# A change to a kernel

A Trainium2 kernel in Tile. Each change is traced through the code before it is run; then its result is given, and at the end why.

## The inputs

From the reference program:

~~~python
D_MODEL = 1024
BATCH = 1
SEQ = 512
DEPTH = 1
SB_HEADS = 16
SB_HEAD_DIM = 64
SB_WIDTH = SB_HEADS * SB_HEAD_DIM
RET_HEADS = 4
RET_QK_DIM = 256
RET_V_DIM = 2 * RET_QK_DIM
RET_QK_WIDTH = RET_HEADS * RET_QK_DIM
RET_V_WIDTH = RET_HEADS * RET_V_DIM
N_BRANCH = 2
BLOCK = 128
D_FF = -(-8 * D_MODEL // (3 * 256)) * 256
ROPE_BASE = 10000.0
EPS = 1e-6
N_MOD = 6
IN_SPLITS = (SB_WIDTH, 2 * SB_WIDTH, 3 * SB_WIDTH,
             3 * SB_WIDTH + RET_QK_WIDTH,
             3 * SB_WIDTH + 2 * RET_QK_WIDTH,
             3 * SB_WIDTH + 2 * RET_QK_WIDTH + RET_V_WIDTH,
             3 * SB_WIDTH + 2 * RET_QK_WIDTH + 2 * RET_V_WIDTH)
IN_WIDTH = 3 * SB_WIDTH + 2 * RET_QK_WIDTH + 2 * RET_V_WIDTH + N_BRANCH * D_MODEL
kernel_name = 'hybrid_stickbreaking_retention_block'
_drawn_inputs = setup_inputs
def setup_inputs(seed: int = 0) -> dict:
    key = jax.random.key(seed)
    ks = jax.random.split(key, 14)
    def nrm(k, shape, fan_in):
        return jax.random.normal(k, shape, jnp.float32) * (fan_in ** -0.5)
    x = jax.random.normal(ks[0], (BATCH, SEQ, D_MODEL), jnp.float32)
    c = jax.random.normal(ks[1], (BATCH, D_MODEL), jnp.float32)
    w_ada = nrm(ks[2], (DEPTH, D_MODEL, N_MOD * D_MODEL), D_MODEL)
    b_ada = 0.02 * jax.random.normal(ks[3], (DEPTH, N_MOD * D_MODEL), jnp.float32)
    g_norm1 = 1.0 + 0.02 * jax.random.normal(ks[4], (DEPTH, D_MODEL), jnp.float32)
    w_in = nrm(ks[5], (DEPTH, D_MODEL, IN_WIDTH), D_MODEL)
    b_branch = 0.02 * jax.random.normal(ks[6], (DEPTH, N_BRANCH * D_MODEL), jnp.float32)
    w_proj_sb = nrm(ks[7], (DEPTH, SB_WIDTH, D_MODEL), SB_WIDTH)
    w_proj_ret = nrm(ks[8], (DEPTH, RET_V_WIDTH, D_MODEL), RET_V_WIDTH)
    w_out = nrm(ks[9], (DEPTH, D_MODEL, D_MODEL), D_MODEL)
    g_norm2 = 1.0 + 0.02 * jax.random.normal(ks[10], (DEPTH, D_MODEL), jnp.float32)
    w_ffn_in = nrm(ks[11], (DEPTH, D_MODEL, 2 * D_FF), D_MODEL)
    w_ffn_out = nrm(ks[12], (DEPTH, D_FF, D_MODEL), D_FF)
    g_final = 1.0 + 0.02 * jax.random.normal(ks[13], (D_MODEL,), jnp.float32)
    return {'x': x, 'c': c, 'w_ada': w_ada, 'b_ada': b_ada, 'g_norm1': g_norm1,
            'w_in': w_in, 'b_branch': b_branch, 'w_proj_sb': w_proj_sb,
            'w_proj_ret': w_proj_ret, 'w_out': w_out, 'g_norm2': g_norm2,
            'w_ffn_in': w_ffn_in, 'w_ffn_out': w_ffn_out, 'g_final': g_final}
def setup_inputs(seed=0):
    import zlib
    import numpy as np
    out = dict(_drawn_inputs(seed))
    spreads = {}
    factors = {'g_norm1': 4.474, 'b_branch': 8.0, 'g_norm2': 4.448, 'g_final': 2.784}
    for name, (base, spread) in spreads.items():
        noise = np.random.default_rng([zlib.crc32(name.encode()), seed]).standard_normal(out[name].shape)
        drawn = base * np.exp(spread * noise) if base else spread * noise
        out[name] = jnp.asarray(drawn.astype(out[name].dtype))
    for name, factor in factors.items():
        out[name] = (out[name] * factor).astype(out[name].dtype)
    return out
~~~

## The kernel

This version passes the check below. Parts that the changes do not touch are left out, as marked.

~~~python
from contextlib import ExitStack
import numpy as np
import concourse.bacc as _bacc
import concourse.bass as bass
import concourse.tile as tile
from concourse import mybir
from concourse._compat import with_exitstack
from concourse.bass_utils import run_bass_kernel_spmd
F32 = mybir.dt.float32
F32R = mybir.dt.float32r
I32 = mybir.dt.int32
AF = mybir.ActivationFunctionType
# ... lines 13 to 15 left out
P = 128
D = 1024
S = 512
# ... lines 19 to 22 left out
RK = 256
# ... lines 24 to 27 left out
WCOLS = 1024
C_Q, C_K, C_V = 0, 1024, 2048
C_RQ, C_RK, C_RV, C_RG, C_BR = 3072, 4096, 5120, 7168, 9216
PE_SHIFT = (0,)
FF_CHUNKS = ((0, 1), (1, 2), (3, 2), (5, 2), (7, 2), (9, 2))
def weight_plan():
    plan = []
    def add(key, src, r0, nk, cols):
        plan.append((key, src, r0, nk, cols))
    def rng(a, n):
        return [(a, n)]
    for kt in range(KT):
        add(("start", kt), "w_in", kt * P, 1, [(C_RQ, 256), (C_RK, 256), (C_RV, 512)])
    groups = [(("vg", h), (C_RV + h * RV, C_RG + h * RV)) for h in range(1, RH)] + [("sv", (C_V, C_V + 512))]
    for name, cols in groups:
        for half in range(2):
            for c in range(2):
                for piece in range(2):
                    add((name, half, c, piece), "w_in", half * 512 + piece * 256, 2, rng(cols[c], 512))
    for p in range(8):
        add(("sq", p), "w_in", 0, 8, rng(C_Q + p * P, P))
        add(("sk", p), "w_in", 0, 8, rng(C_K + p * P, P))
    for h in range(RH):
        if h:
            for half in range(2):
                for c, at in enumerate((C_RQ, C_RK)):
                    add(("qk", h, half, c), "w_in", half * 512, 4, rng(at + h * RK, RK))
        else:
            for part in range(4):
                add(("rg", 0, part), "w_in", part * 256, 2, rng(C_RG, 512))
        for i in range(4):
# ... lines 59 to 64 stand in the diff
        add(("wo", i), "w_out", 0, 8, rng(i * P, P))
    for p in range(NF // 2):
        for half, c in ((0, 0), (0, 1), (1, 1), (1, 0)):
            add(("ff", p, half, c), "w_ffn_in", half * 512, 4, rng(c * DFF + p * 256, 256))
    for c, (p0, n) in enumerate(FF_CHUNKS):
        for i in range(4):
            add(("fo", c, i), "w_ffn_out", p0 * 256, 2 * n, rng(i * 256, 256))
    return plan
BUFS = dict(raw=3, araw=2, whi=4, wlo=4, h=8, q=8, v=4, s=8, qp=2, o=8, t=7, ps=4, z=3, av=1, sm=12)
PLAN = weight_plan()
WIDX = {e[0]: n for n, e in enumerate(PLAN)}
ADA = (
    [(j, 8 + j) for j in range(8)]
    + [(16 + 2 * i, 17 + 2 * i) for i in range(4)]
# ... lines 79 to 81 left out
SM_BADA, SM_G1, SM_G2, SM_GF, SM_BB, SM_C, SM_N = 0, 48, 56, 64, 72, 88, 96
GEO = ((0, 0, 0, 512), (1, 0, 128, 384), (2, 0, 256, 256), (2, 256, 384, 128))
# ... lines 84 to 87 left out
def kernel_body(
# ... lines 89 to 91 left out
    wp: bass.AP,
# ... lines 93 to 96 left out
):
    nc = tc.nc
    cpool = ctx.enter_context(tc.tile_pool(name="cpool", bufs=1))
    wpool = ctx.enter_context(tc.tile_pool(name="wpool", bufs=1))
    apool = ctx.enter_context(tc.tile_pool(name="apool", bufs=1))
    pspool = ctx.enter_context(tc.tile_pool(name="pspool", bufs=8, space=PSUM))
    dpool = ctx.enter_context(tc.tile_pool(name="dpool", bufs=1, space=DRAM))
    uid = [0]
    def nm(s):
        uid[0] += 1
        return f"{s}_{uid[0]}"
    def ps():
        return pspool.tile([P, S], F32, tag="ps", bufs=BUFS["ps"], name=nm("ps"))
    def psa():
        return pspool.tile([P, S], F32, tag="av", bufs=BUFS["av"], name=nm("av"))
    def psz():
        return pspool.tile([P, S], F32, tag="z", bufs=BUFS["z"], name=nm("z"))
    def pair(tag):
        return apool.tile([P, 2, S], F32R, tag=tag, bufs=BUFS[tag], name=nm(tag))
    def tmp():
        return apool.tile([P, S], F32, tag="t", bufs=BUFS["t"], name=nm("t"))
    def otile():
        return apool.tile([P, S], F32, tag="o", bufs=BUFS["o"], name=nm("o"))
    def small(n, dt=F32):
        return cpool.tile([P, n], dt, tag=f"sm{n}{dt}", bufs=BUFS["sm"], name=nm("sm"))
# ... lines 122 to 125 left out
    def table(src):
        t = wpool.tile([P, WCOLS], F32, tag="wlo", bufs=BUFS["wlo"], name=nm("table"))
        nc.sync.dma_start(t[:, : src.shape[1]], src)
        return t
    sm = cpool.tile([P, SM_N], F32, name="sm")
    cact = wpool.tile([P, D], F32, tag="whi", bufs=BUFS["whi"], name="cact")
    nc.sync.dma_start(sm, smalls)
    xpairs = [apool.tile([P, 2 * S], F32, tag="q", bufs=BUFS["q"], name=nm("x")) for _ in range(KT // 2)]
# ... lines 134 to 149 left out
    ccol, g1b = mod[:, 0:KT], mod[:, KT : 2 * KT]
    negones = cpool.tile([P, P], F32R, name="negones")
    nc.vector.tensor_scalar_mul(negones, ones, -1.0)
    def load_raw(src, n, tag="raw"):
        raw = wpool.tile([P, WCOLS], F32, tag=tag, bufs=BUFS[tag], name=nm(tag))
        nc.sync.dma_start(raw[:, :n], src[:, :n])
        return raw
    def split(dst_hi, dst_lo, src, scale=1.0, eng=None):
        nc.scalar.activation(dst_hi, src, AF.Copy, scale=scale)
        if isinstance(scale, float) and scale == 1.0:
            return (eng or nc.vector).tensor_sub(dst_lo, src, f(dst_hi))
        return nc.vector.scalar_tensor_tensor(
            dst_lo, src, scale, f(dst_hi), op0=ALU.mult, op1=ALU.subtract
# ... lines 163 to 169 stand in the diff
        n = nk * nc_cols
# ... lines 171 to 177 stand in the diff
        return nc.tensor.matmul(o, lhs, rhs, start=start, stop=stop, skip_group_check=True).ins
    def mm3(o, lh, ll, rh, rl, start, stop):
        mm(o, lh, rh, start, False)
        mm(o, lh, rl, False, False)
        mm(o, ll, rh, False, stop)
    def gemm(o, w, acts, start=True, stop=True, t0=0, t1=S, ks=None):
        hi, lo = w
        n = len(acts)
        for k in ks or range(n):
            a = acts[k]
            ah, al = a if isinstance(a, tuple) else (a[:, 0, :], a[:, 1, :])
            mm3(o, hi[:, k, :], lo[:, k, :], ah[:, t0:t1], al[:, t0:t1],
                start and k == 0, stop and k == n - 1)
            if k == 2 and due:
                due.pop()()
    def ada_raw(n, tag):
        raws = []
        for half in range(2):
            raw = (apool if tag == "s" else wpool).tile([P, D], F32, tag=tag, bufs=BUFS[tag], name=nm(tag))
            nc.sync.dma_start(raw, wada[2 * n + half])
            raws.append(raw)
        return raws
    def ada(n, raws):
        pair_cols = []
        for raw, c in zip(raws, ADA[n]):
            col = small(1)
            nc.vector.scalar_tensor_tensor(
                raw, raw, 1.0, cact, op0=ALU.mult, op1=ALU.mult, accum_out=col
            )
            nc.vector.tensor_add(mod[:, c : c + 1], col, sm[:, SM_BADA + c : SM_BADA + c + 1])
            pair_cols.append(mod[:, c : c + 1])
        return pair_cols
    def gain(scale, g):
        a = small(1)
        nc.vector.scalar_tensor_tensor(a, scale, 1.0, g, op0=ALU.add, op1=ALU.mult)
        return a
    def sumsq(x, acc, eng=None):
        sq = tmp()[:, : x.shape[-1]]
        nc.scalar.activation(sq, x, AF.Square)
        if acc is None:
            return sq
        (eng or nc.vector).tensor_add(acc, acc, sq)
        return acc
    def colsum(o, sq, first=True, last=True):
        for b in range(4):
            mm(o[:, b : b + 1], sq[:, b * P : (b + 1) * P], ones[:, 0:1],
               first and b == 0, last and b == 3)
    def rsqrt(v):
        y, t, w = (small(4)[:, : v.shape[-1]] for _ in range(3))
# ... lines 227 to 229 left out
        nc.vector.tensor_scalar(
            y.bitcast(I32), y.bitcast(I32), -1, 0x5F1FFFF9, op0=ALU.mult, op1=ALU.add
# ... lines 232 to 238 left out
        nc.vector.tensor_scalar(t, w, 0.375, -1.25, op0=ALU.mult, op1=ALU.add)
        nc.vector.tensor_mul(t, t, w)
        nc.vector.scalar_tensor_tensor(y, t, 1.875, y, op0=ALU.add, op1=ALU.mult)
        return y, -k
    def rsqrt_act(v):
        y, t, w = (small(4)[:, : v.shape[-1]] for _ in range(3))
# ... lines 245 to 248 left out
        nc.vector.scalar_tensor_tensor(y, t, 1.5, y, op0=ALU.add, op1=ALU.mult)
        return y, 1.0
    HALVES = (slice(0, 256), slice(256, 512))
    def rsqrt_rows(o, out):
        both = tmp()
        y, t = both[:, 0:256], both[:, 256:512]
        nc.scalar.activation(t, o, AF.Ln, scale=1.0 / D, bias=eps)
        nc.scalar.activation(y, t, AF.Exp, scale=-0.5)
        nc.vector.scalar_tensor_tensor(t, y, -0.5 / D, y, op0=ALU.mult, op1=ALU.mult)
        nc.vector.scalar_tensor_tensor(t, o, D * EPS, t, op0=ALU.add, op1=ALU.mult)
        nc.vector.scalar_tensor_tensor(out, t, 1.5, y, op0=ALU.add, op1=ALU.mult)
    def sigmoid_tables():
        return tc.keep_in_program_order(nc.scalar.preload_act_table_set("sigmoid_and_others"))
    def ln_exp_tables():
        return tc.keep_in_program_order(
            nc.scalar.preload_act_table_set("natural_log_exp_and_others")
        )
    last_diag = [None]
    def bcast(yc, o=None):
        y, cst = yc
        o = o or psz()
        for b in range(4):
            dg = cpool.tile([P, P], F32, tag="diag", bufs=3, name=nm("diag"))
# ... lines 272 to 276 left out
    def rms(o, n):
        v = small(4)
        nc.vector.tensor_scalar(v, o[:, 0:4], 1.0 / n, EPS, op0=ALU.mult, op1=ALU.add)
        return rsqrt_act(v)
    def modulated(x, r, a, sh):
        xn = tmp()
        nc.vector.tensor_mul(xn, x, r)
        nc.scalar.activation(xn, xn, AF.Identity, bias=sh, scale=a)
        h = pair("h")
        split(h[:, 0, :], h[:, 1, :], xn)
        return h
    def ada_load(n):
        res = {}
        for half in (1, 0) if n == 0 else (0, 1):
            raw = apool.tile([P, D], F32, tag="s", bufs=BUFS["s"], name=nm("sraw"))
            nc.sync.dma_start(raw, wada[2 * n + half])
            res[half] = raw
        return res
    def start_weight(kt):
        raw = load_raw(wp[WIDX[("start", kt)]], WCOLS)
        hi = wpool.tile([P, WCOLS], F32R, tag="whi", bufs=BUFS["whi"], name=nm("whi"))
        lo = wpool.tile([P, WCOLS], F32R, tag="wlo", bufs=BUFS["wlo"], name=nm("wlo"))
        return raw, hi, lo
    raws, wts = {}, {}
    for kt in range(2):
        raws[kt] = ada_load(kt)
        wts[kt] = start_weight(kt)
    nc.sync.dma_start(con[:, P:], consts[:, P:NCON])
    cols_, mods, ts, hs = {}, {}, {}, []
    def dot(n, half):
        col = small(1)
        raw = raws[n][half]
        nc.vector.scalar_tensor_tensor(
            raw, raw, 1.0, cact, op0=ALU.mult, op1=ALU.mult, accum_out=col
        )
        cols_[n, half] = col
    def dot_pe(n):
        o = ps()
# ... lines 315 to 318 left out
    def mod_shift(n):
        sh = shifts[:, n : n + 1] if n else small(1)
        b = SM_BADA + n
        nc.scalar.activation(sh, cols_[n, 0], AF.Identity, bias=sm[:, b : b + 1])
        mods[n, 0] = sh
    def mod_gain(n):
        a = small(1)
        nc.scalar.activation(a, cols_[n, 1], AF.Identity, bias=g1b[:, n : n + 1],
                             scale=sm[:, SM_G1 + n : SM_G1 + n + 1])
        mods[n, 1] = a
    def w_hi(n):
        raw, hi, _ = wts[n]
        nc.scalar.activation(hi, raw, AF.Copy)
    def w_lo(n):
        raw, hi, lo = wts[n]
# ... lines 334 to 340 left out
    def h_hi(n, hv=ALL):
        if n == len(hs):
            hs.append(pair("h"))
        nc.scalar.activation(hs[n][:, 0, hv], ts[n][:, hv], AF.Identity, bias=mods[n, 0])
    def h_lo(n):
        nc.vector.scalar_tensor_tensor(
            hs[n][:, 1, :], ts[n], mods[n, 0], f(hs[n][:, 0, :]), op0=ALU.add, op1=ALU.subtract
        )
    with tc.manual_schedule(engines={nc.vector.engine, nc.scalar.engine, nc.tensor.engine}):
        nc.scalar.preload_act_table_set("natural_log_exp_and_others")
        busy = ps()
        def keep_busy(n, busy=busy):
            for _ in range(n):
                mm(busy, negones, negones[:, 0:1].to_broadcast([P, S]), True, True)
        keep_busy(5)
        c = sm[:, SM_C : SM_C + KT]
        nc.scalar.activation(ccol, c, AF.Exp, scale=-1.0)
        nc.vector.tensor_scalar(ccol, ccol, 1.0, None, op0=ALU.add)
# ... lines 359 to 364 left out
        nc.vector.scalar_tensor_tensor(
            g1b, sm[:, SM_BADA + KT : SM_BADA + 2 * KT], 1.0, sm[:, SM_G1 : SM_G1 + KT],
            op0=ALU.add, op1=ALU.mult,
# ... lines 368 to 370 left out
        for j in range(KT):
# ... lines 372 to 380 left out
            elif j == 6:
                nc.scalar.activation(cact[:, S:], cb[1], AF.Copy)
        s0, s1 = (psz()[:, 0:256] for _ in range(2))
# ... lines 384 to 399 left out
        nc.scalar.activation(ts[0][:, h0], ts[0][:, h0], AF.Identity, bias=mods[0, 0])
        rsqrt_rows(s1, r1[:, h1])
        h_t(0, h1)
        nc.scalar.activation(ts[0][:, h1], ts[0][:, h1], AF.Identity, bias=mods[0, 0])
        hs.append(pair("h"))
        w_hi(1)
        qk_ps = [ps() for _ in range(3)] + [psa()]
        v_ps = [ps()] + [psz() for _ in range(3)]
# ... lines 408 to 413 left out
        for kt in range(KT):
            nx = kt + 1
# ... lines 416 to 418 left out
            if kt and nx < KT and nx not in PE_SHIFT:
                dot(nx, 0)
            if kt:
                h_lo(kt)
            raw, hi, lo = wts[kt]
            ah, al = hs[kt][:, 0, :], hs[kt][:, 1, :]
            z = kt == KT - 1
            if kt == 0:
# ... lines 427 to 429 left out
            elif z:
# ... lines 431 to 447 left out
            if kt == 5:
                nc.scalar.activation(hs[0][:, 0, :], ts[0], AF.Copy)
            elif z:
                nc.vector.tensor_sub(hs[0][:, 1, :], ts[0], f(hs[0][:, 0, :]))
# ... lines 452 to 464 left out
    def sb_qk_store(p, qp, kp):
        qhl, khl = pair("qp"), pair("qp")
        split(qhl[:, 0, :], qhl[:, 1, :], qp, 0.125)
        split(khl[:, 0, :], khl[:, 1, :], kp)
        kt_ = pair("q")
        for hf in range(2):
            r = slice(hf * HD, hf * HD + HD)
            qt = pair("q")
            nc.sync.dma_start(f(qt[0:HD]), f(qhl[r]))
            nc.sync.dma_start(f(qt[HD:P]), f(qhl[r]))
            nc.sync.dma_start(f(kt_[0:HD, hf, :]), f(khl[r, 0, :]))
            nc.sync.dma_start(f(kt_[HD:P, hf, :]), f(khl[r, 1, :]))
            sbq[2 * p + hf] = qt
            sbk[2 * p + hf] = kt_[:, hf, :]
    def sb_qk(p):
        qp, kp = ps(), ps()
        gemm(qp, weight(("sq", p)), hs)
        gemm(kp, weight(("sk", p)), hs)
        low = last_low[0]
# ... lines 484 to 490 left out
    def sticks():
        sets = []
        for _ in range(2):
            big, rest = [raw_quarter("s") for _ in range(2)], tmp()
# ... lines 495 to 500 left out
    def sb_front(h):
        q, k = sbq[h], sbk[h]
        z = [psz(), psz(), psz()]
        for i, bank, c, _ in reversed(SEG):
# ... lines 505 to 509 left out
        for segs in ((3,), (2, 0), (1,)):
            for (t4, t1), scale in (((n4, n1), -1.0), ((b4, b1), 1.0)):
                for i, bank, c, at in (SEG[i] for i in segs):
                    w = (i + 1) * P - 1
                    t = t1 if i == 1 else t4
                    nc.scalar.activation(t[:, at : at + w], z[bank][:, c : c + w], AF.Sigmoid, scale=scale)
# ... lines 516 to 521 left out
    def sb_turn(n4, n1, b4, b1):
        at = [ps(), ps(), psa()]
        for i, _, _, a in reversed(SEG):
# ... lines 525 to 530 left out
        for bank in (1,0,2):
            w = TBANKW[bank]
            avs[bank] = hl = pair("s")
            ins = split(hl[:, 0, :w], hl[:, 1, :w], at[bank][:, :w])
        return avs, ins
    def sb_out(h, avs):
        vt = sbv[h // 4]
        o = psa()
        r, hf = (h % 4) // 2, h % 2
        for j in (3, 1, 0, 2):
            bank, c = TGEO[j]
            w = S - j * P
            v = vt[j // 2][:, j % 2, r * 256 + hf * P : r * 256 + hf * P + P]
# ... lines 544 to 546 left out
        nc.scalar.activation(u, o, AF.Copy)
# ... lines 548 to 556 left out
    def rotary(p1, p2):
        res = []
        for c1, c2, op in ((cosT, sinT, ALU.subtract), (sinT, cosT, ALU.add)):
            m1, m2 = tmp(), tmp()
            nc.vector.tensor_mul(m1, p1, c1)
            nc.vector.tensor_mul(m2, p2, c2)
            nc.vector.tensor_tensor(m1, m1, m2, op=op)
            hl = pair("q")
            split(hl[:, 0, :], hl[:, 1, :], m1)
            res.append(hl)
        return res
    def tok_proj_wide(banks, ws):
        for part, key in enumerate(ws):
            hi, lo = weight(key)
            for k in range(2):
                h = hs[2 * part + k]
# ... lines 573 to 578 left out
    def ret_v(banks):
        vt = [pair("v") for _ in range(4)]
        for t, o in zip(vt, banks):
            split(t[:, 0, :], t[:, 1, :], o)
        return vt
    def ret_scores(h, qk):
        q1, q2, k1, k2 = qk
        z = [psz(), psz(), psz()]
        st = {}
        for j in (3, 2, 1, 0):
            bank, c, t0, w = GEO[j]
            js = slice(j * P, (j + 1) * P)
            for n, (q, k) in enumerate(((q1, k1), (q2, k2))):
                mm3(z[bank][:, c : c + w], k[:, 0, js], k[:, 1, js], q[:, 0, t0:S], q[:, 1, t0:S],
                    n == 0 and j != 2, n == 1)
        for j in (3, 2, 1, 0):
            bank, c, t0, w = GEO[j]
            if bank not in st:
                st[bank] = pair("s")
            hl = st[bank]
            split(hl[:, 0, c : c + w], hl[:, 1, c : c + w], z[bank][:, c : c + w],
                  gk[:, h * 4 + j : h * 4 + j + 1])
        for bank, c, _, _ in reversed(GEO):
            causal(st[bank], c)
        return st
    def ret_scale(h, ssq):
        v = small(4)
        nc.vector.tensor_mul(v, ssq, gq2[:, h * 4 : h * 4 + 4])
        nc.vector.tensor_scalar(v, v, 1.0, EPS, op0=ALU.mult, op1=ALU.add)
# ... lines 608 to 610 left out
    def ret_out(h, st, vt):
        banks = [psz(), psz(), psz(), psa()]
        ssq = small(4)
        for b, o in enumerate(banks):
            for j in range(b + 1):
                bank, c, t0, _ = GEO[j]
                at = c + b * P - t0
                x, y = (st[bank][:, i, at : at + P] for i in range(2))
                mm(o, x, vt[j][:, 0, :], j == 0, False)
                mm(o, x, vt[j][:, 1, :], False, False)
                mm(o, y, vt[j][:, 0, :], False, j == b)
            nc.scalar.activation(tmp(), o, AF.Square, accum_out=ssq[:, b : b + 1])
        return banks, ret_scale(h, ssq)
    def ret_silu(h):
        banks = [ps() for _ in range(4)]
        tok_proj_wide(banks, [("rg", h, part) for part in range(4)])
        sgs = []
        for o in banks:
            sg = tmp()
            nc.scalar.activation(sg, o, AF.Silu)
            sgs.append(sg)
        return sgs
    def ret_gate(h, banks, y, sgs, between=lambda: None):
        for b, (o, sg) in enumerate(zip(banks, sgs)):
            nc.vector.scalar_tensor_tensor(sg, o, y[:, b : b + 1], sg, op0=ALU.mult, op1=ALU.mult)
        ys = []
        for e, o in enumerate((psz(), psz(), psz(), psa())):
            for b, sg in enumerate(sgs):
                nc.tensor.transpose(o[:, b * P : (b + 1) * P], sg[:, e * P : (e + 1) * P], ident)
            hl = pair("s")
# ... lines 641 to 648 stand in the diff
    vspill = dpool.tile([8, P, 2, S], F32, name="vspill")
    def ret_proj(h, ys, before=lambda i: None):
        for i in range(4):
            before(i)
            hi, lo = weight(("pr", h, i))
            for c in range(2):
                o = ps()
                gemm(o, (hi[:, :, c * P : (c + 1) * P], lo[:, :, c * P : (c + 1) * P]), ys)
                t = otile()
                nc.scalar.activation(t, o, AF.Copy)
                if h == 0:
                    nc.sync.dma_start(spill[2 * i + c], t)
                else:
# ... lines 662 to 668 stand in the diff
        return g, two[:, S:]
    def ret_mix(d):
        g, r = gate(8 + d)
        nc.sync.dma_start(r, spill[d])
        late_mixes.append((d, g, r))
    late_mixes = []
    def ret_mixed():
        while late_mixes:
# ... lines 677 to 684 stand in the diff
        n = later.pop(0)
        return n, ada_raw(n, tag)
    def ada_after(ins, loaded=None):
        with tc.issue_after(ins.ins):
            n, raws = loaded or ada_early()
            sh, sc = ada(n, raws)
            if 12 <= n < 20:
                j = n - 12
                gains2.append((gain(sc, sm[:, SM_G2 + j : SM_G2 + j + 1]), sh))
    def quarter(tag):
        return pair(tag).rearrange("p a b -> p (a b)")
    def tiles(t):
        return t.rearrange("p (k c) -> p k c", k=4)
    def raw_quarter(tag):
        return apool.tile([P, 2 * S], F32, tag=tag, bufs=BUFS[tag], name=nm(tag))
    def wtile(tag):
        if tag in ("s", "h", "q", "v"):
            return quarter(tag)
        return wpool.tile([P, WCOLS], F32R, tag=tag, bufs=BUFS[tag], name=nm(tag))
    def low_dma(src, hi, lo):
        nc.scalar.activation(lo, f(hi), AF.Copy, scale=-1.0)
        nc.gpsimd.dma_start(lo, src.bitcast(F32R), accum_op=ALU.add)
        return hi, lo
    def split_dma(src, hi, lo):
        return low_dma(src, high(src, hi), lo)
    def high(t, hi):
        nc.scalar.activation(hi, t, AF.Copy)
        return hi
    def low(t, hi, lo):
        last_low[0] = nc.vector.tensor_sub(lo, t, f(hi))
        return hi, lo
    def sv_acts():
        def part_of(lo, kh, th):
            return [hs[4 * kh + k][:, lo, th * 256 : th * 256 + 256] for k in range(4)]
        acts = {}
        for key, kh, th in (("A11", 0, 0), ("A12", 1, 0), ("A22", 1, 1)):
            acts[key] = part_of(0, kh, th), part_of(1, kh, th)
# ... lines 722 to 725 left out
        def parts(t, tag):
            n = 2 if tag == "o" else 4
            his, los = [], []
            for k in range(0, 4, n):
                hi, lo = (
                    apool.tile([P, n * 256], F32R, tag=tag, bufs=BUFS[tag], name=nm(tag)) for _ in range(2)
                )
                src = t[:, k * 256 : (k + n) * 256]
                nc.scalar.activation(hi, src, AF.Copy)
# ... lines 735 to 746 left out
        yield acts
        t, s3 = raw_quarter("s"), raw_quarter("s")
        both = cpool.tile([P, 4], F32, name="both")
        nc.vector.tensor_add(both, shifts[:, 0:4], shifts[:, 4:8])
        s_sum(t, a21, [both[:, k : k + 1] for k in range(4)], a22, ALU.add, ALU.add)
        yield
        acts["S1"] = parts(t, "q")
        s_sum(t, t, low_k, a11, ALU.subtract, ALU.subtract)
        yield
        acts["S2"] = parts(t, "q")
        yield
        for k in range(4):
            nc.vector.tensor_sub(s3[:, k * 256 : k * 256 + 256], a11[k][0], a21[k][0])
        yield
        acts["S3"] = parts(s3, "qp")
        s_sum(t, a12, high_k, t, ALU.add, ALU.subtract)
        yield
        acts["S4"] = parts(t, "o")
        yield
    def sv_raw(name, half, c, piece, tag):
        if tag == "s":
            r = raw_quarter(tag)
        else:
            r = wpool.tile([P, WCOLS], F32, tag=tag, bufs=BUFS[tag], name=nm(tag))
        nc.sync.dma_start(r, wp[WIDX[name, half, c, piece]])
        return r
    def sv_parts(raw, dma=False, tags=("whi", "wlo")):
        hi, lo = wtile(tags[0]), wtile(tags[1])
        return split_dma(raw, hi, lo) if dma else low(raw, high(raw, hi), lo)
    def sv_product(key, pieces, banks=None):
        ah, al = sacts[key]
        first = banks is None
        banks = banks or [ps(), ps()]
        for n, (hi, lo) in enumerate(pieces):
            for k in range(2):
                wh, wl = (t[:, k * 512 : k * 512 + 512] for t in (hi, lo))
                for b, o in enumerate(banks):
                    c = slice(b * P, b * P + P)
                    x, y = ah[2 * n + k][:, c], al[2 * n + k][:, c]
                    mm(o, x, wh, first and n == 0 and k == 0, False)
# ... lines 787 to 790 left out
    def sv_store(n, hc, srcs):
        for g in range(2):
            vt = vts[2 * hc + g, n] = pair("v" if hc == 0 else "s")
            for b in range(2):
                t4 = vt[:, b, :].rearrange("p (r s d) -> p r s d", r=2, s=4)
                src = srcs[b][:, g * 256 : g * 256 + 256].rearrange("p (r s d) -> p r s d", r=2, s=2)
                split(t4[:, :, 0:4:3, :], t4[:, :, 1:3, :], src)
            if hc:
                nc.sync.dma_start(vspill[2 * g + n], f(vt))
    rvts, rsgs = {}, {}
    def rv_store(n, hc, srcs):
        for b in range(2):
# ... lines 803 to 806 left out
            else:
                vt = rvts[2 * n + b] = pair("v")
                split(vt[:, 0, :], vt[:, 1, :], srcs[b])
    PI = range(2)
    def sub(a, b, out):
        for x, y, o in zip(a, b, out):
            nc.vector.tensor_sub(o, x, y)
    def seven(name, h, gate, store, scores=lambda: None, outs=lambda: None, first=False, early=3):
        w1, b11, b12, b22 = [], [], [], []
        def ahead(i):
            if i == 0 and not b11:
                b11.extend(sv_raw(name, 0, 0, n, "s") for n in PI)
                b12.extend(sv_raw(name, 0, 1, n, "araw") for n in PI)
            elif i == 1 and not w1:
# ... lines 821 to 827 stand in the diff
                nc.scalar.activation(t, o, AF.Copy)
            return us
        if first:
            ahead(0)
            ahead(1)
            x = sv_product("A11", w1)
# ... lines 834 to 839 stand in the diff
            x = sv_product("A11", w1)
        z = copied(x, [ps() for _ in PI])
        w2 = [sv_parts(r) for r in b21]
        loaded = [ada_early("s") for _ in range(early)]
        w6 = [sv_parts(t) for t in b22]
        sub(b21, b22, b21)
        store(0, 0, sv_product("A12", w2, x))
        w5 = [sv_parts(t) for t in b11]
        for two in loaded:
            ada_after(last_low[0], two)
        sv_product("S2", w6, z)
        u2 = copied(z, [tmp() for _ in PI])
        w7 = [sv_parts(t) for t in b12]
        v = sv_product("S1", w5)
        b22 = [sv_raw(name, 1, 1, n, "s") for n in PI]
        w4 = [sv_parts(t) for t in b21]
        sv_product("S3", w7, z)
        c22 = copied(z, [tmp() for _ in PI])
        scores()
        for t, o in zip(c22, v):
            nc.vector.tensor_add(t, t, o)
        store(1, 1, c22)
        w3 = [sv_parts(t) for t in b22]
        store(1, 0, sv_product("A22", w4, z))
        outs()
        for t, o in zip(u2, sv_product("S4", w3, v)):
            nc.vector.tensor_add(t, t, o)
        store(0, 1, u2)
    def quarter_product(key, w, o, first=False):
        hi, lo = (tiles(t) for t in w)
        ah, al = sacts[key]
        for i in PI:
            c, oc = slice(i * P, i * P + P), o[:, i * 256 : i * 256 + 256]
# ... lines 873 to 887 stand in the diff
        nc.vector.tensor_sub(b11, b12, b11)
        w5 = sv_parts(b11)
        nc.vector.tensor_sub(b12, b22, b12)
        w3 = sv_parts(b22)
        nc.vector.tensor_sub(b22, b22, b11)
        x, z, v = ps(), ps(), ps()
        quarter_product("A11", w1, x, True)
# ... lines 895 to 923 stand in the diff
    sgs = ret_silu(0)
    steps = sv_acts()
    sacts = next(steps)
    for _ in steps:
        pass
    outs = ret_out(0, st, vt)
    for h in range(3):
        ys = []
        qk = ret_qk(h + 1, lambda: ys.extend(ret_gate(h, *outs, sgs)))
# ... lines 933 to 946 stand in the diff
    def sb_v(g):
        sbv[g] = [pair("v") for _ in PI]
# ... lines 949 to 965 stand in the diff
            ins = act_table
            if h:
                if h % 8 == 1 and h > 8:
                    sb_v(2)
                    sb_v(3)
                avs, ins = sb_turn(*fronts.pop(h - 1))
            if h < 16:
                fronts[h] = sb_front(h)
                sb_scan(*fronts[h])
            with tc.issue_after(ins.ins):
                sb_sums()
                ret_mixed()
            if h:
                if h % 2:
                    o_sb[h // 2] = otile()
                due.append(lambda: sb_out(h - 1, avs))
    for h in range(17):
# ... lines 983 to 998 stand in the diff
        split(hl[:, 0, :], hl[:, 1, :], o_sb[j])
        acts.append(hl)
    ms = []
    for d in range(8):
        o = ps()
        gemm(o, weight(("ps", d)), acts)
# ... lines 1005 to 1010 stand in the diff
        ins = split(hl[:, 0, :], hl[:, 1, :], t)
# ... lines 1012 to 1017 stand in the diff
            c = half.start + b * P
            mm(o[:, b : b + 1], sq[:, c : c + P], ones[:, 0:1], b == 0, b == 1)
        return o
    def half_scale(o, then=lambda: None):
        v = small(4)[:, 0:2]
        nc.vector.tensor_scalar(v, o[:, 0:2], 1.0 / D, EPS, op0=ALU.mult, op1=ALU.add)
        then()
        y, cst = rsqrt_act(v)
        dgs = []
        for b in range(2):
            dg = cpool.tile([P, P], F32, tag="diag", bufs=3, name=nm("diag"))
            nc.vector.tensor_scalar(dg, ident, y[:, b : b + 1], cst, op0=ALU.mult, op1=ALU.mult)
# ... lines 1030 to 1036 left out
    def half_rms(sq, half):
        return half_bcast(half_scale(half_colsum(sq, half)))
    x1 = [None] * 8
    def residual(d, o, gcol, hv=slice(0, S)):
        return nc.vector.scalar_tensor_tensor(
            x1[d][:, hv], o[:, hv], mod[:, gcol + d : gcol + d + 1], x1[d][:, hv],
            op0=ALU.mult, op1=ALU.add,
# ... lines 1044 to 1050 left out
    def high7(key, src, tags):
        acts7[key] = two = [quarter(t) for t in tags]
        for n, t in enumerate(two):
            ins = nc.scalar.activation(
                parted(t)[:, :, 0, :], src[:, n * S : n * S + S].rearrange("p (k c) -> p k c", k=2), AF.Copy
            )
        return ins.ins
    def low7(key, src, halves=(0, 1)):
        for n in halves:
            t = parted(acts7[key][n])
            ins = nc.vector.tensor_sub(
                t[:, :, 1, :], src[:, n * S : n * S + S].rearrange("p (k c) -> p k c", k=2), f(t[:, :, 0, :])
            )
        return ins.ins
    def act7(key, k):
        t = acts7[key][k // 2]
# ... lines 1067 to 1071 left out
    def load_ff(p, half, c, tag):
        if tag in ("h", "q"):
            r = raw_quarter(tag)
            nc.sync.dma_start(r, wp[WIDX["ff", p, half, c]])
            return r
        r = wpool.tile([P, WCOLS], F32, tag=tag, bufs=BUFS[tag], name=nm(tag))
        nc.sync.dma_start(r, wp[WIDX["ff", p, half, c]])
        return r
    SUM = {5: ((0, 1), (0, 0)), 6: ((1, 1), 5), 4: ((1, 0), 6), 7: ((1, 1), (0, 1))}
    def load_raws(p, quarters):
        raw = raws_of.setdefault(p, {})
        for q in quarters:
            if q not in raw:
                raw[q] = load_ff(p, *q, "araw" if q[1] else "raw")
    def sums(p, **tags):
        raw, t = raws_of[p], sums_of.setdefault(p, {})
        for key, tag in tags.items():
            n = int(key[1])
            a, b = SUM[n]
            t[n] = raw_quarter(tag)
            ins = nc.vector.tensor_sub(t[n], raw[a], t[b] if b in t else raw[b])
        return ins.ins
    def prepare(p, n, tags=None):
        if n < 3:
# ... lines 1096 to 1098 left out
            w = (low(raw, high(raw, hi), lo) if p >= WIDE and n in LOWD else
                 low_dma(wp[WIDX["ff", p, n - 1, 0]], high(raw, hi), lo))
        elif n == 3:
            raw = raws_of[p][1, 1] if p >= WIDE else load_ff(p, 1, 1, "raw")
            w = low(raw, high(raw, wtile("whi")), wtile("wlo"))
        else:
            t = sums_of[p][n]
            w = low(t, high(t, wtile("whi")), wtile("wlo"))
        ready[p, n] = w
    def prepare_item(it):
        if it[0] == "out":
            _, c, i, j = it
# ... lines 1111 to 1116 left out
        elif p > 1 and n == 7:
            sums(p, t7="h")
        elif n == 4 and 4 not in sums_of[p]:
# ... lines 1120 to 1123 left out
        elif n == 2 and 6 in sums_of.get(p, {}):
            sums(p, t4="h")
    SEVEN = {1: "A11", 2: "A12", 3: "S4", 4: "A22", 5: "S1", 6: "S2", 7: "S3"}
    part = {}
    def product(p, n, o, first, last, at=None, then=None, late=None):
        hi, lo = (tiles(t) for t in ready.pop((p, n)))
        ah, al, _ = zip(*(act7(SEVEN[n], k) for k in range(4)))
        early = ((hi, ah), (lo, ah)) if late == "a" else ((hi, ah), (hi, al))
        rest = (hi, al) if late == "a" else (lo, ah)
        for i in range(2):
            c = slice(i * P, (i + 1) * P)
            for k in range(4):
# ... lines 1136 to 1138 left out
                a, z = first and i == 0 and k == 0, last and i == 1 and k == 3
                if late:
                    for n_, (w, x) in enumerate(early):
# ... lines 1142 to 1144 left out
        if late:
            w, x = rest
            for i in range(2):
                c = slice(i * P, (i + 1) * P)
                for k in range(4):
                    ins = mm(o[:, i * 256 : (i + 1) * 256], w[:, k, c], x[k],
                             False, last and i == 1 and k == 3)
            return ins
    def wide_product(p, n, banks, first, last):
        hi, lo = (tiles(t) for t in ready.pop((p, n)))
        for i, o in enumerate(banks):
            c = slice(i * P, (i + 1) * P)
            for k in range(4):
                mm(o, hi[:, k, c], act7(SEVEN[n], k)[2], first and k == 0, False)
# ... lines 1159 to 1162 left out
    def both_sums(banks, t=None):
        t = t or tmp()
        for i, o in enumerate(banks):
            c = t[:, i * 256 : i * 256 + 256]
            nc.scalar.activation(c, o[:, 0:256], AF.Copy)
# ... lines 1168 to 1176 left out
    def run_wide(p, n):
        d = part.setdefault(p, {})
        alone = "s0" in d
        if n == (6 if alone else 1):
            d["z"] = [ps(), ps()]
        elif n == 5:
            d["v"] = [ps(), ps()]
        elif n == 2:
# ... lines 1185 to 1190 left out
        elif n == 5:
            d["p5"] = both_sums(banks)
        elif n == 6:
            d["u2"] = added(banks)
        elif n == 2:
            s0 = both_added(d["p1"], banks)
            nc.scalar.activation(s0, s0, AF.Silu)
        elif n == 7:
            u3 = added(banks)
            nc.vector.tensor_add(d["p5"], d["p5"], u3)
        elif n == 3:
            both_added(d["u2"], banks)
            nc.vector.tensor_mul(d["u2"], d["u2"], d["s0" if alone else "p1"])
        elif n == 4:
            c21 = added(banks)
            nc.scalar.activation(c21, c21, AF.Silu)
            nc.vector.tensor_mul(c21, c21, d["p5"])
            store_act(p, d["u2"], c21)
    def store_act(p, *halves):
        tag = "h" if chunk_of[p] % 2 else "s"
        hi, lo = pair(tag), pair(tag)
        for hv, t in zip(HALVES, halves):
            split(hi[:, :, hv], lo[:, :, hv], t.rearrange("p (a b) -> p a b", a=2))
        ff_acts[chunk_of[p]] += [(hi[:, i, :], lo[:, i, :]) for i in range(2)]
        del part[p]
    def run_product(p, n):
# ... lines 1217 to 1219 left out
        if n in (1, 4):
            d["xy"[n > 1]] = ps()
        elif n in (5, 6, 7):
# ... lines 1223 to 1225 left out
    def take_out(p, n):
        d = part[p]
        if n == 1:
            d["p1"] = tmp()
            nc.scalar.activation(d["p1"], d["x"], AF.Copy)
        elif n == 2:
            d["s0"] = tmp()
            nc.scalar.activation(d["s0"], d["x"], AF.Silu)
        elif n == 6:
            d["u2"] = tmp()
            nc.vector.tensor_add(d["u2"], d["z"], d["p1"])
        elif n == 5:
            d["c22"] = tmp()
            nc.scalar.activation(d["c22"], d["v"], AF.Copy)
        elif n == 7:
# ... lines 1241 to 1243 left out
        elif n == 4:
            nc.vector.tensor_add(d["u3"], d["y"], d["u3"])
            nc.scalar.activation(d["u3"], d["u3"], AF.Silu)
        elif n == 3:
# ... lines 1248 to 1251 left out
    def out_weight(c, i):
        idx = WIDX["fo", c, i]
        nk = PLAN[idx][3]
        n = nk * 256
        raw = load_raw(wp[idx], n)[:, :n]
        hi, lo = wtile("whi")[:, :n], wtile("wlo")[:, :n]
        split(hi, lo, raw)
# ... lines 1259 to 1262 left out
    def run_out(c, i, j):
        o = psa() if j else psz()
        gemm(o, ready["out", c, i].pop(0), ff_acts[c])
# ... lines 1266 to 1271 left out
    outs = []
    for c, (p0, n) in enumerate(FF_CHUNKS):
        for p in range(p0, p0 + n):
            wide = p >= WIDE
            kept = 2 if c == NC - 1 else 0
            for m in (1, 5, 6, 2, 7, 3, 4) if wide else (1, 6, 5, 7, 2, 4, 3):
                if (p, m) not in FIRST:
                    work.append((p, m))
                    count = (m in (5, 2, 3, 4,)) if wide else 2 * (m in (5, 4))
                    while count and len(outs) > kept:
                        work.append(outs.pop(0))
                        count -= 1
        work += outs
        outs = [("out", c, i, j) for i in range(4) for j in range(2)]
# ... lines 1286 to 1291 left out
    for d in range(4):
        o = ps()
        gemm(o, weight(("wo", d)), ms)
# ... lines 1295 to 1301 left out
        with tc.issue_after(last_sq.ins), tc.issue_after(res.ins):
# ... lines 1303 to 1305 left out
            elif d == 1:
# ... lines 1307 to 1309 left out
            elif d == 2:
# ... lines 1311 to 1313 left out
    banks = {d: ps() for d in tail}
    wts = {d: weight(("wo", d)) for d in tail}
    h0, h1 = HALVES
    with tc.manual_schedule(engines={nc.vector.engine, nc.scalar.engine, nc.tensor.engine}):
        def wo(d, hv, ks):
            gemm(banks[d][:, hv], wts[d], ms, t0=hv.start, t1=hv.stop, ks=ks)
# ... lines 1320 to 1325 left out
        def scaled(m, kh, ks, hv, r):
            for k in ks:
# ... lines 1328 to 1330 left out
                nc.scalar.activation(xn, xn, AF.Identity, bias=sh, scale=a)
# ... lines 1332 to 1344 left out
        m00, m01 = raw_quarter("s"), raw_quarter("s")
# ... lines 1346 to 1365 left out
        d0["x"], d0["x2"], d1["x"], d0["y"] = (ps() for _ in range(4))
        c1 = []
        product(0, 1, d0["x"], True, True, 7, lambda: c1.append(half_colsum(acc, h1)))
        first = load_ff(1, 1, 0, "raw")
        raws_of[1][1, 0] = first
        b_hi = high(first, wtile("whi"))
# ... lines 1372 to 1375 left out
        nc.scalar.activation(d0["p1"], d0["x"], AF.Copy)
        ready[1, 2] = low_dma(wp[WIDX["ff", 1, 1, 0]], b_hi, wtile("wlo"))
        k5 = high(t0[5], wtile("whi"))
        r1 = []
        product(0, 2, d0["x2"], True, True, 4, lambda: r1.append(half_bcast(g1)))
        m11, m10 = raw_quarter("h"), raw_quarter("h")
# ... lines 1382 to 1390 left out
        k1 = high(raws_of[2][0, 0], wtile("s"))
        s1, s2, s3, s4 = m11, raw_quarter("h"), m10, m01
# ... lines 1393 to 1399 left out
        nc.scalar.activation(d1["p1"], d1["x"], AF.Copy)
        product(0, 4, d0["y"], True, True, late="a")
        d1["x2"] = ps()
        product(1, 2, d1["x2"], True, True)
        d0["z"], d0["v"], d0["w"] = psz(), psz(), psz()
        product(0, 6, d0["z"], True, True, late="a")
        high7("S1", s1, ("qp", "q"))
        ready[2, 1] = low_dma(wp[WIDX["ff", 2, 0, 0]], k1, wtile("s"))
# ... lines 1408 to 1439 left out
        t1 = sums_of[1]
        k6 = high(t1[6], wtile("whi"))
# ... lines 1442 to 1446 left out
        held = sums(1, t4="h")
    def after_opening():
        hold = ExitStack()
        for ins in (held, held_act, held_pe):
# ... lines 1451 to 1508 left out
        def row_sums(o, sq, first=False, last=False):
# ... lines 1510 to 1556 left out
        for key in ((0, 1), (1, 0), (1, 1)):
# ... lines 1558 to 1578 left out
def host_constants():
    half = RK // 2
# ... lines 1581 to 1595 left out
def pack(arrs):
    wp = np.zeros((len(PLAN), P, WCOLS), np.float32)
    for n, (_, src, r0, nk, cols) in enumerate(PLAN):
# ... lines 1599 to 1623 left out
def kernel(**inputs):
    arrs = {k: np.asarray(v) for k, v in inputs.items()}
    ins = pack(arrs)
# ... lines 1627 to 1635 left out
    first, second = np.asarray(r.results[0]["out_0_dram"]).reshape(2, -1)
    return np.ascontiguousarray(np.concatenate([first.reshape(D, -1).T, second.reshape(-1, D)], 0))[None]
~~~

## The check

Each version is built for the chip and then run in the instruction-level simulator with its race detector on. The run must end, and the outputs must be finite and agree with the reference within bounds. A version can fail by a data race, a semaphore race, a deadlock, NaN or inf, wrong values, a read of memory that it has not written, or a refusal by the build. The simulator fills memory that was never written with NaN and refuses most reads of bytes that still belong to an earlier tile. Tile gives a tile its slot at its first write; tiles of one tag take their slots in the order in which the code first writes them, while other ready work may be reordered; a deadlock over slots is found when the kernel is built. The race detector takes semaphore waits and drains, with what follows from them, as order. Queue order serves between TensorE's matmuls and transposes, except in the row-tile case below; on another engine it does not order a compute instruction's write after an earlier compute instruction's read, whatever the distance. It also counts as data races, when nothing orders them, two engines on one PSUM bank and 32-partition quadrant, reads included; two matmuls from different row tiles of one tiling mode into one bank and quadrant; and two Pool instructions in which different Q7 cores both read or both write the same 16 partitions, the cores being counted from each operand's start partition. A wait on an engine's compute instruction covers its earlier compute instructions. Most reads of SBUF or PSUM bytes last written under another tensor's name are refused, padding included.

## Change 1, to the kernel above

~~~diff
--- before.py
+++ after.py
@@ -59,6 +59,10 @@
             add(("pr", h, i), "w_proj_ret", h * RV, 4, rng(i * 256, 256))
     for i in range(8):
         add(("ps", i), "w_proj_sb", 0, 8, rng(i * P, P))
+    for g in range(2):
+        for half in range(2):
+            for c in range(2):
+                add(("gates", g, half, c), "w_in", half * 512, 4, rng(C_BR + g * 512 + c * 256, 256))
     for i in range(16):
         add(("br", i), "w_in", 0, 8, rng(C_BR + i * P, P))
     for i in range(8):
@@ -163,7 +167,7 @@
         )
     last_low = [None]
     due = []
-    def weight(key, eng=None):
+    def weight(key, adding=False):
         idx = WIDX[key]
         _, _, _, nk, cols = PLAN[idx]
         nc_cols = sum(n for _, n in cols)
@@ -171,7 +175,11 @@
         raw = load_raw(wp[idx], n)
         hi = wpool.tile([P, WCOLS], F32R, tag="whi", bufs=BUFS["whi"], name=nm("whi"))
         lo = wpool.tile([P, WCOLS], F32R, tag="wlo", bufs=BUFS["wlo"], name=nm("wlo"))
-        last_low[0] = split(hi[:, :n], lo[:, :n], raw[:, :n], eng=eng)
+        if adding:
+            nc.scalar.activation(hi[:, :n], raw[:, :n], AF.Copy)
+            low_dma(wp[idx][:, :n], hi[:, :n], lo[:, :n])
+        else:
+            last_low[0] = split(hi[:, :n], lo[:, :n], raw[:, :n])
         v = lambda t: t[:, :n].rearrange("p (k c) -> p k c", k=nk)
         return v(hi), v(lo)
     def mm(o, lhs, rhs, start, stop):
@@ -641,8 +649,6 @@
             ins = split(hl[:, 0, :], hl[:, 1, :], o)
             ys.append(hl)
             between()
-        for _ in range(1 if h == 0 else 0):
-            ada_after(ins)
         return ys
     spill = dpool.tile([8, P, S], F32, name="spill")
     gspill = dpool.tile([8, P, S], F32, name="gspill")
@@ -662,7 +668,7 @@
                     nc.gpsimd.dma_start(spill[2 * i + c], t, accum_op=ALU.add)
     def gate(i):
         o = ps()
-        gemm(o, weight(("br", i)), hs)
+        gemm(o, weight(("br", i), True), hs)
         two = wpool.tile([P, WCOLS], F32, tag="araw", bufs=BUFS["araw"], name=nm("g"))
         g = two[:, :S]
         nc.scalar.activation(g, o, AF.Sigmoid, bias=sm[:, SM_BB + i : SM_BB + i + 1])
@@ -677,8 +683,6 @@
             d, g, r = late_mixes.pop()
             nc.vector.tensor_mul(g, g, r)
             nc.sync.dma_start(spill[d], g)
-    def sb_mix(d):
-        nc.sync.dma_start(gspill[d], gate(d)[0])
     gains2 = []
     later = list(range(8, 24))
     def ada_early(tag="araw"):
@@ -821,7 +825,7 @@
                 w1.extend(sv_parts(r, False, ("whi", "wlo") if first else "vv") for r in b11)
             elif i == 2:
                 b22.extend(sv_raw(name, 1, 1, n, "s") for n in PI)
-            elif i == 3:
+            elif i == 3 and not first:
                 sub(b12, b11, b11)
         def copied(z, us):
             for t, o in zip(us, z):
@@ -834,6 +838,8 @@
         ys = gate()
         ret_proj(h, ys, ahead)
         b21 = [sv_raw(name, 1, 0, n, "raw") for n in PI]
+        if first:
+            sub(b12, b11, b11)
         sub(b22, b12, b12)
         sub(b22, b11, b22)
         if not first:
@@ -873,15 +879,20 @@
             for k in range(4):
                 mm3(oc, hi[:, k, c], lo[:, k, c], ah[k], al[k],
                     first and i == 0 and k == 0, i == 1 and k == 3)
-    def ret_qk(h, between):
+    def quarters(key, between, late, biases=(None, None)):
         def load(half, c, tag):
             r = wpool.tile([P, WCOLS], F32, tag=tag, bufs=BUFS[tag], name=nm(tag))
-            nc.sync.dma_start(r, wp[WIDX["qk", h, half, c]])
+            nc.sync.dma_start(r, wp[WIDX[(*key, half, c)]])
             return r
         def turned(t):
             return t.rearrange("p (f h c) -> p h f c", f=2, h=2)
         def as_two(o):
             return o.rearrange("p (f c) -> p f c", f=2)
+        def take(out, o, bias):
+            if bias is None:
+                return nc.scalar.activation(out, as_two(o), AF.Copy)
+            for f_ in PI:
+                nc.scalar.activation(out[:, f_], as_two(o)[:, f_], AF.Identity, bias=bias[f_])
         b11, b12 = (load(0, c, "araw") for c in PI)
         b21, b22 = (load(1, c, "raw") for c in PI)
         w1 = sv_parts(b11)
@@ -895,29 +906,40 @@
         nc.scalar.activation(z, x, AF.Copy)
         quarter_product("S1", w5, v, True)
         w6 = sv_parts(b22)
-        between()
+        if not late:
+            between()
         p5 = tmp()
         nc.scalar.activation(p5, v, AF.Copy)
         quarter_product("S2", w6, z)
         w7 = sv_parts(b12)
-        q, k = raw_quarter("s"), raw_quarter("s")
-        kt, qt = turned(k), turned(q)
-        nc.scalar.activation(kt[:, 0], as_two(z), AF.Copy)
+        out1, out2 = raw_quarter("s"), raw_quarter("s")
+        t1, t2 = turned(out1), turned(out2)
+        take(t2[:, 0], z, biases[1])
         quarter_product("S4", w3, v)
-        nc.vector.tensor_add(kt[:, 0], kt[:, 0], as_two(v))
+        nc.vector.tensor_add(t2[:, 0], t2[:, 0], as_two(v))
+        if late:
+            between()
         w2 = sv_parts(b21)
         nc.vector.tensor_sub(b21, b21, b22)
         quarter_product("S3", w7, z)
-        nc.scalar.activation(kt[:, 1], as_two(z), AF.Copy)
-        nc.vector.tensor_add(kt[:, 1], kt[:, 1], as_two(p5))
+        take(t2[:, 1], z, biases[1])
+        nc.vector.tensor_add(t2[:, 1], t2[:, 1], as_two(p5))
         w4 = sv_parts(b21)
         quarter_product("A12", w2, x)
-        nc.scalar.activation(qt[:, 0], as_two(x), AF.Copy)
-        k1, k2 = rotary(k[:, 0:S], k[:, S:])
+        take(t1[:, 0], x, biases[0])
+        yield out2
         quarter_product("A22", w4, z)
-        nc.scalar.activation(qt[:, 1], as_two(z), AF.Copy)
-        q1, q2 = rotary(q[:, 0:S], q[:, S:])
-        return q1, q2, k1, k2
+        take(t1[:, 1], z, biases[0])
+        yield out1
+    def ret_qk(h, between):
+        k, q = (rotary(t[:, 0:S], t[:, S:]) for t in quarters(("qk", h), between, h == 1))
+        return q + k
+    def early_gates(g):
+        col = SM_BB + 4 * g
+        biases = [[sm[:, col + 2 * c + f_ : col + 2 * c + f_ + 1] for f_ in PI] for c in PI]
+        for c, t in zip((1, 0), quarters(("gates", g), lambda: None, False, biases)):
+            d = 4 * g + 2 * c
+            nc.sync.dma_start(gspill[d : d + 2].rearrange("k p c -> p k c"), t.rearrange("p (k c) -> p k c", k=2))
     qk = rotary(*qk_ps[:2]) + rotary(*qk_ps[2:])
     vt = ret_v(v_ps)
     st = ret_scores(0, qk)
@@ -933,14 +955,14 @@
         st, outs = {}, []
         vt = lambda: [rvts[b] for b in range(4)]
         seven(("vg", h + 1), h, lambda: ys, rv_store, lambda: st.update(ret_scores(h + 1, qk)),
-              lambda: outs.extend(ret_out(h + 1, st, vt())))
+              lambda: outs.extend(ret_out(h + 1, st, vt())), early=3 if h else 1)
         sgs = [rsgs[b] for b in range(4)]
     table_load = []
     def last_gate():
         ys = ret_gate(3, *outs, sgs)
         table_load.append(sigmoid_tables())
         return ys
-    seven("sv", 3, last_gate, sv_store, first=True, early=1)
+    seven("sv", 3, last_gate, sv_store, first=True, early=2)
     act_table = table_load[0]
     diag = table(consts[:, NCON + 2 * S :])
     stick_sets = sticks()
@@ -949,17 +971,22 @@
         for n, vt in enumerate(sbv[g]):
             nc.sync.dma_start(f(vt), vspill[2 * (g - 2) + n])
     sbv.update({g: [vts[g, n] for n in PI] for g in PI})
-    mixes = [(ret_mix, d) for d in range(8)] + [(sb_mix, d) for d in range(8)]
+    def sb_mix(d):
+        o = ps()
+        gemm(o, weight(("br", d)), hs)
+        g = wpool.tile([P, WCOLS], F32, tag="araw", bufs=BUFS["araw"], name=nm("g"))[:, :S]
+        nc.scalar.activation(g, o, AF.Identity, bias=sm[:, SM_BB + d : SM_BB + d + 1])
+        nc.sync.dma_start(gspill[d], g)
+    mixes = [(sb_mix, d) for d in range(8)] + [(ret_mix, d) for d in range(8)]
     def mix(n):
         for _ in range(n):
             fn, d = mixes.pop(0)
             fn(d)
     for p in PI:
+        mix(1)
         low_ = sb_qk(p)
         for _ in range(1):
             ada_after(low_)
-        with tc.issue_after(act_table.ins):
-            mix(1)
     fronts = {}
     def heads(h):
         with tc.issue_after(act_table.ins):
@@ -983,16 +1010,15 @@
         heads(h)
         p = h // 2 + 2
         if p > 7:
-            mix((1, 2, 2, 1, 2)[h - 12])
+            mix(2)
             if h == 16:
                 sb_sums()
-        elif h % 2:
-            mix(1)
+        elif h in (5, 9, 11):
+            mix(2) if h > 5 else mix(0)
         else:
             low_ = sb_qk(p)
-            if h in (2,):
+            if h in (2, 4, 6):
                 ada_after(low_)
-    ln_exp_tables()
     acts = []
     for j in range(8):
         hl = pair("q" if j < 4 else "s")
@@ -1005,6 +1031,7 @@
         r, t = tmp(), tmp()
         nc.sync.dma_start(r, spill[d])
         nc.sync.dma_start(t, gspill[d])
+        nc.scalar.activation(t, t, AF.Sigmoid)
         nc.vector.tensor_mul(t, t, o)
         nc.vector.tensor_add(t, t, r)
         hl = pair("h")
@@ -1012,6 +1039,7 @@
         ms.append(hl)
         if later:
             ada_after(ins)
+    ln_exp_tables()
     def half_colsum(sq, half):
         o = psz()
         for b in range(2):
~~~

### Trace

1. The hunks in order.
   - `weight_plan`: adds 8 `("gates", g, half, c)` rows to `wp`.
   - `weight`: `eng` becomes `adding`, and lo can come from `low_dma`.
   - `ret_gate`: loses its `ada_after`.
   - `gate`: calls `weight(..., True)`.
   - Top-level `sb_mix` and its `gate` call go. A new `sb_mix` stores raw logits to `gspill`.
   - `seven`: for `first`, `sub(b12, b11, b11)` moves after `ret_proj`.
   - `ret_qk`: becomes the generator `quarters` plus a wrapper. `early_gates` is added.
   - `early=` counts change to 3 or 1, and to 2.
   - `mixes` is reordered. `mix(1)` moves before `sb_qk`.
   - The heads loop gets new branches on h.
   - A Sigmoid on `t` joins the final mix, and `ln_exp_tables()` moves after it.

2. Plan rows. `WIDX` is built by enumerating `PLAN`, and `pack` loops over the same list, so indices stay consistent. Each gates row is nk=4 by 256 = 1024 columns, which equals WCOLS. No printed line calls `early_gates`, so these rows are only packed.

3. `weight(..., True)`. ScalarE writes hi, then `low_dma` writes lo = -hi, then a Pool DMA adds the raw bytes from `wp[idx][:, :n]`. That source is F32 bitcast to F32R, the form `low_dma` already uses. Accumulating DMAs belong on the GpSimd queue, and Tile orders activation, DMA and matmul through lo. `raw` has its reader in the hi copy. `last_low` keeps the previous instruction, and `sb_qk` uses plain `weight`, so its `low` is fresh.

4. `seven` with `first`. `w1` reads b11 in `ahead(1)`, before the moved `sub(b12, b11, b11)`. The later `sub(b22, b12, b12)` still follows the moved one, and `sub(b22, b11, b22)` still sees the updated b11, as in the non-first path. Values agree.

5. `quarters`. k is yielded first (`out2` from t2, once fully written), and q second. `k, q = (rotary(...) for t in ...)` binds in that order, and `q + k` is a four-element list, matching `q1, q2, k1, k2 = qk`. With `late`, `between` (h == 1) runs after out1 and out2 are made: two "s" tiles plus four ys is six of 8.

6. `ada_after` count. Before: 1 + 3·3 + 1 + 2 + 1 = 14 of 16. After: the `seven` calls give 3 values (1, 3, 3) = 7, plus 2, plus 2 in the PI loop, plus 3 at h = 2, 4, 6 = 14. The other two go at `if later`, as earlier.

7. Mix count. The PI loop gives 2; h = 9 and 11 give 4; h = 12 to 16 give 10; h = 5 gives 0. Sum 16 = `len(mixes)`, so no pop from an empty list. All eight `gspill` slices are written before being read.

8. `sb_qk` calls. The else branch now takes h = 0, 1, 2, 3, 4, 6, 7, 8, 10, with p = h // 2 + 2 = 2, 2, 3, 3, 4, 5, 5, 6, 7. Pairs 2, 3 and 5 are thus computed twice. Does the repeat exhaust tag "q" (8 slots, three per call)?
   - PI holds 6. `heads(0)` frees the head 0 tile: 3 free, and p=2 takes 3.
   - `heads(1)` frees 2. The repeated p=2 overwrites `sbq[4]`, `sbq[5]` and their keys, so the old three tiles have no later reader and are released.
   - So the second copy fits with the same values. Wasteful, yet not wrong.

9. Who runs `sb_out`? `heads(h)` ends with `due.append(lambda: sb_out(h - 1, avs))`, and only `if k == 2 and due: due.pop()()` in `gemm` is printed as running it. Formerly every h had a gemm after `heads(h)`: odd h through `mix(1)`, even h through `sb_qk`.
   - h = 4: `sb_qk(4)` pops the entry for head 3.
   - h = 5: the branch evaluates `mix(2) if h > 5 else mix(0)`, and 5 > 5 is false. `mix(0)` runs no gemm, so `sb_out(4, avs)` stays queued.
   - h = 6: `heads(6)` calls `sb_turn` for head 5 before any gemm.

10. Can two sets of `avs` live together? Tag "s" has 8 slots. `sticks()` makes two sets, each with `[raw_quarter("s") for _ in range(2)]`, so 4 tiles. They are reused through `stick_sets` for the whole loop; the reusing lines are partly left out, but `sticks()` is called once before the loop. `sb_turn` writes `hl = pair("s")` for banks 1, 0, 2, which is 3 tiles. Head 4's avs hold 3 until `sb_out(4)` reads them. Held at h = 6: 4 + 3 = 7, one free. Head 5's turn needs 3, so its second split must await a release of head 4's avs.

11. Could the scheduler hoist `sb_out(4)` ahead to free them? It uses `o = psa()`, tag "av", `av=1`. `sb_turn(5)` has `at = [ps(), ps(), psa()]`, whose third bank is written earlier in code order. Tiles of one tag are first written in code order, so `sb_out(4)`'s o needs `at[2]` released. `at[2]` is read by the last split (bank 2), into the third "s" tile of head 5's avs. That tile needs a slot from head 4's avs, which needs `sb_out(4)`. The ring is closed.

12. Pop order makes it tighter still. `due.pop()` takes the newest, so `sb_out(5)` takes "av" before `sb_out(4)`. `sb_out(5)` also reads head 5's avs, which cannot all be written. Either order keeps the cycle.

13. Remaining places. The Sigmoid on `t` follows its DMA and precedes the multiply; the stored logit includes its bias through `AF.Identity`. With `ln_exp_tables()` moved later, the sigmoid set stays active for it. Nothing there fails.

14. Weighing. The slot cycle at h = 6 rests on counts: 4 + 3 + 3 = 10 tiles against 8 slots, tied to the single "av" bank. It holds on every schedule, and a deadlock over slots is found while building, before any value is computed. What could still save the version is an unprinted line that drains `due`. The forecast is a deadlock.

Verdict before the run: it deadlocks (chance of passing: 8 in 100).

### Result

The version deadlocked.

~~~text
DeadlockException: Deadlock detected!
Tile s_934_4979 (needed by I-4980, InstActivation from kernel.py::162) is waiting for a slot of tag 's' of pool 'apool' (bufs=8); all of that tag's slots are held by s_741_3973, s_742_3974, s_744_3981, s_745_3982, s_923_4929, s_924_4932, s_925_4935, s_933_4976.
Tile av_944_5025 (needed by I-5026, InstMatmult from kernel.py::186) is waiting for a slot of tag 'av' of pool 'pspool' (bufs=1); all of that tag's slots are held by av_932_4965.
Tile v_1015_5405 (needed by I-5407, InstDMACopy from kernel.py::972) is waiting for a slot of tag 'v' of pool 'apool' (bufs=4); all of that tag's slots are held by v_1013_5401, v_1014_5402, v_703_3746, v_737_3928.
Tile z_1024_5432 (needed by I-5436, InstMatmult from kernel.py::186) is waiting for a slot of tag 'z' of pool 'pspool' (bufs=3); all of that tag's slots are held by z_1023_5431, z_994_5285, z_995_5286.
Tile whi_1037_5506 (needed by I-5508, InstActivation from kernel.py::162) is waiting for a slot of tag 'whi' of pool 'wpool' (bufs=4); all of that tag's slots are held by cact_71, whi_1000_5313, whi_1006_5356, whi_1029_5459.
Tile ps_989_5264 (needed by I-5267, InstMatmult from kernel.py::537) is waiting for a slot of tag 'ps' of pool 'pspool' (bufs=4); all of that tag's slots are held by ps_930_4963, ps_962_5123, ps_963_5124, ps_988_5263.
Tile raw_1076_5723 (needed by I-5724, InstDMACopy from kernel.py::159) is waiting for a slot of tag 'raw' of pool 'wpool' (bufs=3); all of that tag's slots are held by raw_1036_5504, raw_1051_5585, raw_1057_5628.
If the tiles on a line above must be live at the same time, raise bufs= for their tag or give some of them another tag.
  line 1659, in kernel: with tile.TileContext(nc) as tc:
~~~

## Trying a fix

Steps 9 to 12 found it: `s_923`, `s_924`, `s_925` are head 4's avs, `s_934` starves behind `s_933`, and `av_944` waits on `av_932`. Head 5 needs a gemm. Separately, reordered `mixes` leaves two ret_mix entries after h = 16, and no `ret_mixed()` follows.

~~~diff
--- before.py
+++ after.py
@@ -1014,6 +1014,7 @@
             if h == 16:
                 sb_sums()
+                ret_mixed()
         elif h in (5, 9, 11):
-            mix(2) if h > 5 else mix(0)
+            mix(2) if h > 9 else mix(1)
         else:
             low_ = sb_qk(p)
~~~

At h = 5 one gemm now pops head 4's output before the next turn. The mix counts become 2 + 1 + 1 + 2 + 10 = 16, so the list still ends exactly. The added call gates `spill[6]` and `spill[7]` before the final loop reads them. The repeated `sb_qk` calls at h = 1, 3 and 7 stay, and the `sbq` and `sbk` tiles they replace should be released unread. The remaining risk is a slot fault or tolerance fault that the first deadlock hid. Chance of passing: 80 in 100.

The patched version passed the check.

The pass confirms that the slot ring at h = 5 and 6 is gone. What lacked a gemm was the trip h = 5, which has to run head 4's output, and not head 5, whose own output is run in the trip h = 6. No run tested `ret_mixed()` at h == 16 alone, so its need rests on the code, and the patched version was not run on a chip. The patch cures the fault and keeps the rest of the change; one mix moves from h = 9 to h = 5. It leaves the repeated `sb_qk` at h = 1, 3 and 7, which recomputes pairs 2, 3 and 5 and had no part in the deadlock.

## Why change 1 failed

Tiles of one tag are first written in code order, a rule of Tile. With `av=1`, an output that `due.pop()` traces later therefore cannot overtake the turn whose "s" tiles wait for it. The earlier kernel was protected by `mix(1)` on each odd h below 12.

The second fault has a rule of the code: `ret_mix` only queues its multiply and store, and `ret_mixed()` must run after the last one. Formerly the `sb_mix` entries came last.

On a chip. The build stops while the instructions are being ordered, so no program exists and nothing reaches a chip.

The trace in hindsight. The forecast of a deadlock was right, and by the real cause. Steps 10 to 12 hold, and so does step 9's finding about h = 5 and 6: 4 + 3 + 3 = 10 tiles against 8 slots. Step 9's account of the former gemms is right only below h = 12: from 12 on, even trips too ran `mix` and not `sb_qk`. Step 6's 14 and step 7's 16 also recount.

Step 10 rested on left-out lines for the reuse of the stick sets; the held tiles in the message bear it out. Step 14's doubt about an unseen line that drains `due` is settled too: none did in time.

Step 13's "Nothing there fails" is false by the code. In the order of step 7, h = 16 runs `ret_mix` for d = 6 and 7 after `heads(16)` has called `ret_mixed()`, and no printed line calls it again. `spill[6]` and `spill[7]` would be read without their gate. The build's stop hid this, and the patched version mends it with `ret_mixed()` at h == 16.

To carry over. When a change removes, moves or reorders work that incidentally drains a deferred queue, check each loop trip, the last one included, for a remaining call that drains it. Then count the slots that a deferred reader keeps held, and check whether a last-in pop and a single-slot tag place that reader behind the very work it must release.
